# Final RMS norm computed in token columns and spread back through PSUM, with the per-layer embedding stage given its own pool and the output written in smaller chunks

A Trainium2 kernel in Tile, reviewed for correctness before it was run.

## The reference

~~~python
import jax, jax.numpy as jnp
from jax import lax
import numpy as np
D_MODEL = 2048
BATCH = 1
SEQ = 256
DEPTH = 2
N_A_LAYERS = DEPTH // 2
N_B_LAYERS = DEPTH - N_A_LAYERS
PLE_DIM = 256
D_FF = 4 * D_MODEL
HGRN_HEAD_DIM = 128
HGRN_HEADS = D_MODEL // HGRN_HEAD_DIM
HGRN_CHUNK = 16
FOX_HEAD_DIM = 128
FOX_HEADS = D_MODEL // FOX_HEAD_DIM
Q_BLOCK = 128
EPS = 1e-6
kernel_name = "yoco_hgrn2_fox_hybrid"
def rms_norm(x, gain):
    xf = x.astype(jnp.float32)
    y = xf * lax.rsqrt(jnp.mean(xf * xf, axis=-1, keepdims=True) + EPS)
    return (y * gain.astype(jnp.float32)).astype(x.dtype)
def hgrn2_mixer(u, w_in, lb, head_gain, w_out):
    bsz, seq, _ = u.shape
    nc = seq // HGRN_CHUNK
    q, f, i, g = jnp.split(u @ w_in, 4, axis=-1)
    def to_chunks(t):
        t = t.reshape(bsz, nc, HGRN_CHUNK, HGRN_HEADS, HGRN_HEAD_DIM)
        return t.transpose(0, 3, 1, 2, 4).astype(jnp.float32)
    lb_h = lb.astype(jnp.float32).reshape(HGRN_HEADS, 1, 1, HGRN_HEAD_DIM)
    fg = lb_h + (1.0 - lb_h) * jax.nn.sigmoid(to_chunks(f))
    k = 1.0 - fg
    b = jnp.cumsum(jnp.log(fg), axis=3)
    b_last = b[:, :, :, -1:, :]
    qc = jax.nn.silu(to_chunks(q)) * (HGRN_HEAD_DIM ** -0.5)
    v = to_chunks(i)
    q_in = qc * jnp.exp(b)
    k_in = k * jnp.exp(-b)
    k_end = k * jnp.exp(b_last - b)
    causal = jnp.tril(jnp.ones((HGRN_CHUNK, HGRN_CHUNK), dtype=bool))
    att = jnp.where(causal, jnp.einsum('bhncd,bhnsd->bhncs', q_in, k_in), 0.0)
    o_intra = jnp.einsum('bhncs,bhnse->bhnce', att, v)
    def step(state, inp):
        q_n, k_n, v_n, dec_n = inp
        o_n = jnp.einsum('bhcd,bhde->bhce', q_n, state)
        state = dec_n[..., None] * state + jnp.einsum('bhcd,bhce->bhde', k_n, v_n)
        return state, o_n
    xs = (jnp.moveaxis(q_in, 2, 0), jnp.moveaxis(k_end, 2, 0), jnp.moveaxis(v, 2, 0),
          jnp.moveaxis(jnp.exp(b_last[:, :, :, 0, :]), 2, 0))
    init = jnp.zeros((bsz, HGRN_HEADS, HGRN_HEAD_DIM, HGRN_HEAD_DIM), jnp.float32)
    _, o_inter = lax.scan(step, init, xs)
    o = o_intra + jnp.moveaxis(o_inter, 0, 2)
    o = o.transpose(0, 2, 3, 1, 4).reshape(bsz, seq, HGRN_HEADS, HGRN_HEAD_DIM)
    o = o * lax.rsqrt(jnp.mean(o * o, axis=-1, keepdims=True) + EPS) * head_gain.astype(jnp.float32)
    o = o.reshape(bsz, seq, D_MODEL) * jax.nn.silu(g.astype(jnp.float32))
    return o.astype(u.dtype) @ w_out
def shared_kv(stream, kv_norm, w_kvf, b_f):
    bsz, seq, _ = stream.shape
    hk = rms_norm(stream, kv_norm) @ w_kvf
    k = hk[..., :D_MODEL].reshape(bsz, seq, FOX_HEADS, FOX_HEAD_DIM)
    v = hk[..., D_MODEL:2 * D_MODEL].reshape(bsz, seq, FOX_HEADS, FOX_HEAD_DIM)
    f_logit = hk[..., 2 * D_MODEL:].astype(jnp.float32) + b_f.astype(jnp.float32)
    dcum = jnp.cumsum(jax.nn.log_sigmoid(f_logit), axis=1).transpose(0, 2, 1)
    return k, v, dcum
def fox_mixer(u, k, v, dcum, w_q, w_out):
    bsz, seq, _ = u.shape
    q = (u @ w_q).reshape(bsz, seq, FOX_HEADS, FOX_HEAD_DIM) * (FOX_HEAD_DIM ** -0.5)
    outs = []
    for blk in range(seq // Q_BLOCK):
        start, end = blk * Q_BLOCK, (blk + 1) * Q_BLOCK
        logits = jnp.einsum('bqhd,bkhd->bhqk', q[:, start:end], k[:, :end]).astype(jnp.float32)
        logits = logits + dcum[:, :, start:end, None] - dcum[:, :, None, :end]
        causal = jnp.arange(start, end)[:, None] >= jnp.arange(end)[None, :]
        probs = jax.nn.softmax(jnp.where(causal, logits, -jnp.inf), axis=-1)
        outs.append(jnp.einsum('bhqk,bkhd->bqhd', probs.astype(v.dtype), v[:, :end]))
    o = jnp.concatenate(outs, axis=1).reshape(bsz, seq, D_MODEL)
    return o @ w_out
def sq_relu_mlp(u, w_up, w_down):
    hid = jax.nn.relu(u @ w_up)
    return (hid * hid) @ w_down
def setup_inputs(seed: int = 0) -> dict:
    key = jax.random.key(seed)
    ks = jax.random.split(key, 20)
    f32 = jnp.float32
    def dense(k, shape, fan_in):
        return jax.random.normal(k, shape, f32) * (fan_in ** -0.5)
    def gain(k, shape):
        return 1.0 + 0.02 * jax.random.normal(k, shape, f32)
    return {
        "x": jax.random.normal(ks[0], (BATCH, SEQ, D_MODEL), f32),
        "p": jax.random.normal(ks[1], (DEPTH, BATCH, SEQ, PLE_DIM), f32),
        "mix_norm": gain(ks[2], (DEPTH, D_MODEL)),
        "mlp_norm": gain(ks[3], (DEPTH, D_MODEL)),
        "ple_norm": gain(ks[4], (DEPTH, D_MODEL)),
        "w_a_in": dense(ks[5], (N_A_LAYERS, D_MODEL, 4 * D_MODEL), D_MODEL),
        "a_lb_logits": 0.3 * jax.random.normal(ks[6], (N_A_LAYERS + 1, D_MODEL), f32),
        "a_head_gain": gain(ks[7], (N_A_LAYERS, HGRN_HEAD_DIM)),
        "w_a_out": dense(ks[8], (N_A_LAYERS, D_MODEL, D_MODEL), D_MODEL),
        "kv_norm": gain(ks[9], (D_MODEL,)),
        "w_kvf": dense(ks[10], (D_MODEL, 2 * D_MODEL + FOX_HEADS), D_MODEL),
        "b_f": 2.0 + 0.5 * jax.random.normal(ks[11], (FOX_HEADS,), f32),
        "w_b_q": dense(ks[12], (N_B_LAYERS, D_MODEL, D_MODEL), D_MODEL),
        "w_b_out": dense(ks[13], (N_B_LAYERS, D_MODEL, D_MODEL), D_MODEL),
        "w_mlp_up": dense(ks[14], (DEPTH, D_MODEL, D_FF), D_MODEL),
        "w_mlp_down": dense(ks[15], (DEPTH, D_FF, D_MODEL), D_FF),
        "w_ple_gate": dense(ks[16], (DEPTH, D_MODEL, D_MODEL), D_MODEL),
        "w_ple_up": dense(ks[17], (DEPTH, PLE_DIM, D_MODEL), PLE_DIM),
        "final_norm": gain(ks[18], (D_MODEL,)),
    }
def reference(x, p, mix_norm, mlp_norm, ple_norm, w_a_in, a_lb_logits, a_head_gain, w_a_out,
              kv_norm, w_kvf, b_f, w_b_q, w_b_out, w_mlp_up, w_mlp_down, w_ple_gate, w_ple_up,
              final_norm):
    lb_all = jnp.cumsum(jax.nn.softmax(a_lb_logits.astype(jnp.float32), axis=0), axis=0)
    h = x
    k_sh = v_sh = d_sh = None
    for layer in range(DEPTH):
        u = rms_norm(h, mix_norm[layer])
        if layer < N_A_LAYERS:
            h = h + hgrn2_mixer(u, w_a_in[layer], lb_all[layer], a_head_gain[layer], w_a_out[layer])
        else:
            j = layer - N_A_LAYERS
            h = h + fox_mixer(u, k_sh, v_sh, d_sh, w_b_q[j], w_b_out[j])
        h = h + sq_relu_mlp(rms_norm(h, mlp_norm[layer]), w_mlp_up[layer], w_mlp_down[layer])
        gate = jax.nn.sigmoid(rms_norm(h, ple_norm[layer]) @ w_ple_gate[layer])
        h = h + (p[layer].astype(h.dtype) @ w_ple_up[layer]) * gate
        if layer == N_A_LAYERS - 1:
            k_sh, v_sh, d_sh = shared_kv(h, kv_norm, w_kvf, b_f)
    return rms_norm(h, final_norm)
_drawn_inputs = setup_inputs
def setup_inputs(seed=0):
    import zlib
    import numpy as np
    out = dict(_drawn_inputs(seed))
    spreads = {}
    factors = {'mix_norm': 3.406,
     'mlp_norm': 2.716,
     'ple_norm': 8.0,
     'a_head_gain': 4.834,
     'kv_norm': 8.0,
     'final_norm': 2.847}
    for name, (base, spread) in spreads.items():
        noise = np.random.default_rng([zlib.crc32(name.encode()), seed]).standard_normal(out[name].shape)
        drawn = base * np.exp(spread * noise) if base else spread * noise
        out[name] = __import__('jax').numpy.asarray(drawn.astype(out[name].dtype))
    for name, factor in factors.items():
        out[name] = (out[name] * factor).astype(out[name].dtype)
    return out
~~~

## The kernel before

This version passed the check below.

~~~python
from contextlib import ExitStack
import numpy as np
import concourse.bass as bass
import concourse.tile as tile
from concourse import mybir
from concourse._compat import with_exitstack
from concourse.masks import make_identity
F32 = mybir.dt.float32
F32R = mybir.dt.float32r
U32 = mybir.dt.uint32
AF = mybir.ActivationFunctionType
ALU = mybir.AluOpType
AX = mybir.AxisListType
PSUM = bass.MemoryType.PSUM
P = 128
T = 256
D = 2048
KC = D // P
NB = 4
NH = 16
EPS = 1e-6
HSCALE = 128 ** -0.5
BIG = 3.0e38
VC = 416
WARM = 10
G_MIX, G_MLP, G_PLE, G_KV, G_FIN = 0, 2, 4, 6, 7
@with_exitstack
def yoco_kernel(ctx, tc, a, out):
    nc = tc.nc
    base = ctx.enter_context(tc.tile_pool(name="base", bufs=1))
    wp = ctx.enter_context(tc.tile_pool(name="wp", bufs=1))
    dram = ctx.enter_context(tc.tile_pool(name="dram", bufs=1, space=bass.MemoryType.DRAM))
    psm = ctx.enter_context(tc.tile_pool(name="psm", bufs=4, space=PSUM))
    def ctile(shape, name, dt=F32):
        return base.tile(shape, dt, name=name, tag=name)
    eps_t = ctile([P, 1], "eps_t")
    nc.gpsimd.memset(eps_t, EPS)
    scrap = ctile([P, 1], "scrap")
    nc.scalar.activation(scrap, eps_t, AF.Exp)
    ones = ctile([P, P], "ones")
    nc.gpsimd.memset(ones, 1.0)
    warm = psm.tile([P, 2, T], F32, name="warm", tag="mm")
    for _ in range(WARM):
        nc.tensor.matmul(warm[:, 0, :P], ones, ones, start=True, stop=True)
    ident = ctile([P, P], "ident")
    make_identity(nc, ident)
    gains = ctile([P, 8, KC], "gains")
    nc.scalar.dma_start(gains, a["gains"])
    lbl = ctile([P, 2, NH], "lbl")
    nc.gpsimd.dma_start(lbl, a["lb"])
    hgain = ctile([P, 1], "hgain")
    nc.gpsimd.dma_start(hgain, a["head_gain"])
    h = ctile([P, KC, T], "h")
    slot_shape = [P, KC, 2, T]
    def slot(which, name):
        return base.tile(slot_shape, F32R, name=name, tag="slot" + which)
    def load_slab(src, n, parts, before=None):
        raw = wp.tile([P, D], F32, name="raw", tag="raw", bufs=3)
        m = n // parts
        if not before:
            nc.sync.dma_start(raw[:, :n], src)
        got = []
        for i in range(parts):
            r = raw[:, i * m : (i + 1) * m]
            if before:
                before[i]()
                nc.sync.dma_start(r, src[:, i * m : (i + 1) * m])
            hi = wp.tile([P, 1024], F32R, name="whi", tag="whi", bufs=4)
            lo = wp.tile([P, 1024], F32R, name="wlo", tag="wlo", bufs=4)
            nc.scalar.copy(hi[:, :m], r)
            nc.vector.tensor_tensor(lo[:, :m], r, hi[:, :m].bitcast(F32), op=ALU.subtract)
            got.append((hi, lo))
        return got
    def wk(pair, k, lo):
        return pair[lo][:, k * P : (k + 1) * P]
    def mm_tile(src, act, mode3=False, kcs=KC):
        pairs = load_slab(src, kcs * P, 2 if kcs > 8 else 1)
        return mm_split(pairs, act, mode3, kcs)
    def mm_split(pairs, act, mode3=False, kcs=KC, off=0):
        ps = psm.tile([P, 2, T], F32, name="ps", tag="mm")
        for k in range(kcs):
            kk = k + off
            pair, kl = pairs[kk // 8], kk % 8
            st, sp = k == 0, k == kcs - 1
            if mode3:
                o = ps[:, 0, :]
                nc.tensor.matmul(o, wk(pair, kl, 0), act[:, k, 0, :], start=st, stop=False)
                nc.tensor.matmul(o, wk(pair, kl, 0), act[:, k, 1, :], start=False, stop=False)
                nc.tensor.matmul(o, wk(pair, kl, 1), act[:, k, 0, :], start=False, stop=sp)
            else:
                nc.tensor.matmul(ps, wk(pair, kl, 0), act[:, k, :, :], start=st, stop=False, skip_group_check=True)
                nc.tensor.matmul(ps[:, 1, :], wk(pair, kl, 1), act[:, k, 0, :], start=False, stop=sp, skip_group_check=True)
        return ps
    def mm_tokens(src, act, cols, before=None, after=None):
        pst = [psm.tile([P, 512], F32, name=f"pst{t}", tag="mm") for t in range(2)]
        for q in range(4):
            bef = before(q) if before else None
            parts = len(bef) if bef else 2
            pairs = load_slab(src(q), 4 * cols, parts, bef)
            for k in range(4):
                kk, m = 4 * q + k, 4 // parts
                hi, lo = (x[:, k % m * cols : (k % m + 1) * cols] for x in pairs[k // m])
                st, sp = kk == 0, kk == KC - 1
                for t in range(2):
                    o = pst[t][:, :cols]
                    tok = slice(t * P, (t + 1) * P)
                    nc.tensor.matmul(o, act[:, kk, 0, tok], hi, start=st, stop=False)
                    nc.tensor.matmul(o, act[:, kk, 0, tok], lo, start=False, stop=False)
                    nc.tensor.matmul(o, act[:, kk, 1, tok], hi, start=False, stop=sp)
            if after:
                after(q)
        return pst
    def summed(pool, ps, name):
        c = pool.tile([P, T], F32, name="corr", tag="corr", bufs=2)
        nc.scalar.copy(c, ps[:, 1, :])
        t = pool.tile([P, T], F32, name=name, tag="summed", bufs=2)
        nc.vector.tensor_tensor(t, ps[:, 0, :], c, op=ALU.add)
        return t
    class Stats:
        sq = None
        def __init__(self):
            self.acc = base.tile([P, T], F32, name="ssq", tag="ssq", bufs=2)
            self.n = 0
        def add(self, k, last=False):
            if last:
                self.sq = base.tile([P, T], F32, name="sq", tag="sq", bufs=2)
                nc.scalar.activation(self.sq, h[:, k, :], AF.Square)
            elif self.n == 0:
                nc.scalar.activation(self.acc, h[:, k, :], AF.Square)
            else:
                sq = base.tile([P, T], F32, name="sq", tag="sq", bufs=2)
                nc.scalar.activation(sq, h[:, k, :], AF.Square)
                nc.vector.tensor_tensor(self.acc, self.acc, sq, op=ALU.add)
            self.n += 1
        def rstd(self):
            ps = psm.tile([P, 2, T], F32, name="ps_ssq", tag="mm")
            nc.tensor.matmul(ps[:, 0, :], ones, self.acc, start=True, stop=self.sq is None)
            if self.sq is not None:
                nc.tensor.matmul(ps[:, 0, :], ones, self.sq, start=False, stop=True)
            r = base.tile([P, T], F32, name="rstd", tag="rstd", bufs=1)
            nc.scalar.activation(r, ps[:, 0, :], AF.Sqrt, bias=eps_t, scale=1.0 / D)
            nc.vector.reciprocal(r, r)
            return r
        def rstd_both(self, pool, tag):
            ps = pool.tile([P, 2, T], F32, name="ps_ssqt", tag=tag)
            for t in range(2):
                nc.tensor.matmul(ps[:, 1, t : t + 1], self.acc[:, t * P : (t + 1) * P], ones[:, 0:1], start=True, stop=True)
            nc.tensor.matmul(ps[:, 0, :], ones, self.acc, start=True, stop=True)
            r = base.tile([P, T + 2], F32, name="rstd_t", tag="rstd_t", bufs=1)
            nc.scalar.activation(r, ps.rearrange("p a b -> p (a b)")[:, : T + 2], AF.Sqrt, bias=eps_t, scale=1.0 / D)
            nc.vector.reciprocal(r[:, T:], r[:, T:])
            nc.vector.reciprocal(r[:, :T], r[:, :T])
            return r[:, :T], r[:, T:]
    def scaled_split(u, k, g):
        gk = gains[:, g, k : k + 1]
        nc.scalar.activation(u[:, k, 0, :], h[:, k, :], AF.Copy, scale=gk)
        nc.vector.scalar_tensor_tensor(u[:, k, 1, :], h[:, k, :], gk, u[:, k, 0, :].bitcast(F32), op0=ALU.mult, op1=ALU.subtract)
    def plain_split(dst, k, src):
        nc.scalar.copy(dst[:, k, 0, :], src)
        nc.vector.tensor_tensor(dst[:, k, 1, :], src, dst[:, k, 0, :].bitcast(F32), op=ALU.subtract)
    def out_proj(src, act, u, g):
        stats = Stats()
        for n in range(KC):
            ps = mm_tile(src(n), act)
            nc.vector.tensor_tensor(h[:, n, :], ps[:, 0, :], h[:, n, :], op=ALU.add)
            nc.vector.tensor_tensor(h[:, n, :], ps[:, 1, :], h[:, n, :], op=ALU.add)
            scaled_split(u, n, g)
            stats.add(n)
        return stats
    def mlp(layer, u, stats, slots, u2, g2, pool):
        hid = {}
        rs = []
        def up(b):
            hid[b] = slot(slots[b % 2], f"hid{layer}_{b}")
            for n in range(KC):
                ps = mm_tile(a["w_up"][layer, b * KC + n], u)
                if not rs:
                    rs.append(stats.rstd())
                t = summed(pool, ps, "up")
                nc.vector.scalar_tensor_tensor(t, t, 0.0, rs[0], op0=ALU.max, op1=ALU.mult)
                s = pool.tile([P, T], F32, name="hsq", tag="hsq", bufs=2)
                nc.scalar.activation(s, t, AF.Square)
                plain_split(hid[b], n, s)
        st2 = Stats()
        def down(b):
            for n in range(KC):
                ps = mm_tile(a["w_down"][layer, b * KC + n], hid[b])
                nc.vector.tensor_tensor(h[:, n, :], ps[:, 0, :], h[:, n, :], op=ALU.add)
                nc.vector.tensor_tensor(h[:, n, :], ps[:, 1, :], h[:, n, :], op=ALU.add)
                if b == NB - 1:
                    scaled_split(u2(), n, g2)
                    st2.add(n)
        up(0)
        for b in range(1, NB):
            up(b)
            down(b - 1)
        down(NB - 1)
        return st2
    def ple(layer, u, stats, after, pool):
        praw = pool.tile([P, 2, T], F32, name="praw", tag="praw", bufs=1)
        nc.gpsimd.dma_start(praw, a["pT"][layer])
        pt = pool.tile([P, 2, 2, T], F32R, name="pt", tag="pt", bufs=1)
        for k in range(2):
            plain_split(pt, k, praw[:, k, :])
        rstd = None
        wu = None
        for n in range(KC):
            if n % 8 == 0:
                wu = load_slab(a["w_pu"][layer, n // 8], D, 2)
            pu = mm_split(wu, pt, kcs=2, off=2 * (n % 8))
            ut = summed(pool, pu, "pup")
            up = pool.tile([P, T], F32, name="up", tag="up", bufs=2)
            nc.vector.tensor_copy(up, ut)
            last = layer == 1 and n == KC - 1
            ps = mm_tile(a["w_pg"][layer, n], u, last)
            rstd = rstd or stats.rstd()
            if last:
                t = pool.tile([P, T], F32, name="gate", tag="summed", bufs=2)
                nc.vector.tensor_tensor(t, ps[:, 0, :], rstd, op=ALU.mult)
            else:
                t = summed(pool, ps, "gate")
                nc.vector.tensor_tensor(t, t, rstd, op=ALU.mult)
            s = pool.tile([P, T], F32, name="sig", tag="sig", bufs=2)
            nc.scalar.activation(s, t, AF.Sigmoid)
            if last:
                nc.scalar.activation(scrap, s[:, 0:1], AF.Sqrt)
            nc.vector.tensor_tensor(up, up, s, op=ALU.mult)
            nc.vector.tensor_tensor(h[:, n, :], h[:, n, :], up, op=ALU.add)
            after(n)
    lb = ctile([P, NH], "lb")
    omlb = ctile([P, NH], "omlb")
    nomlb = ctile([P, NH], "nomlb")
    lt = ctile([P, 3, NH], "lt")
    nc.vector.tensor_max(lt[:, 0, :], lbl[:, 0, :], lbl[:, 1, :])
    for j in range(2):
        nc.vector.tensor_tensor(lt[:, 1 + j, :], lbl[:, j, :], lt[:, 0, :], op=ALU.subtract)
    nc.scalar.activation(lt[:, 1:3, :], lt[:, 1:3, :], AF.Exp)
    nc.vector.tensor_tensor(lt[:, 0, :], lt[:, 1, :], lt[:, 2, :], op=ALU.add)
    nc.vector.reciprocal(lt[:, 0, :], lt[:, 0, :])
    nc.vector.tensor_tensor(lb, lt[:, 1, :], lt[:, 0, :], op=ALU.mult)
    nc.vector.tensor_scalar(omlb, lb, -1.0, 1.0, op0=ALU.mult, op1=ALU.add)
    nc.vector.tensor_scalar(nomlb, omlb, -1.0, None, op0=ALU.mult)
    u_a = slot("A", "u_a")
    o_a = slot("B", "o_a")
    with tc.tile_pool(name="hg", bufs=2) as hp, tc.tile_pool(name="hps", bufs=1, space=PSUM) as hps:
        mD = hp.tile([P, 2, P], F32, name="mD", bufs=1)
        nc.gpsimd.memset(mD, 0.0)
        for t in range(2):
            for j in range(4):
                blk = mD[32 * j : 32 * j + 32, t, 32 * j : 32 * j + 32]
                nc.gpsimd.memset(blk, 1.0)
                nc.gpsimd.affine_select(blk, blk, pattern=[[1, 32]], compare_op=ALU.is_ge, fill=0.0, base=0, channel_multiplier=-1)
        msel = hp.tile([P, P + 3], F32, name="msel", bufs=1)
        nc.gpsimd.memset(msel, 0.0)
        nc.gpsimd.memset(msel[:, 3:4], 1.0 / P)
        mselr = hp.tile([P, P + 3], F32R, name="mselr", bufs=1)
        nc.vector.tensor_copy(mselr, msel)
        NBF = 2
        d0s, d1s, atts, facs = [], [], [], []
        for i in range(NBF):
            d0s.append(hp.tile([P, 16, 16], F32, name=f"d0_{i}", bufs=1))
            d1 = hp.tile([P, 16, 16], F32, name=f"d1_{i}", bufs=1)
            nc.gpsimd.memset(d1, 0.0)
            d1s.append(d1)
            at = hp.tile([P, 2, P], F32, name=f"att_{i}", bufs=1)
            nc.gpsimd.memset(at, 0.0)
            atts.append(at)
            f = hp.tile([P, 4, 16], F32, name=f"fac_{i}", bufs=1)
            nc.gpsimd.memset(f, 0.0)
            facs.append(f)
        st4 = hp.tile([P, 16], F32, name="st4", bufs=1)
        st8 = hp.tile([P, 16], F32, name="st8", bufs=1)
        for s_, g_ in ((st4, 4), (st8, 8)):
            nc.gpsimd.memset(s_, 0.0)
            nc.gpsimd.memset(s_.rearrange("p (g c) -> p g c", c=g_)[:, :, 0:1], 1.0)
        def ev(x):
            return x.rearrange("p (b e c) -> p b e c", e=2, c=16)[:, :, 0, :]
        def od(x):
            return x.rearrange("p (b e c) -> p b e c", e=2, c=16)[:, :, 1, :]
        def bc(x, n=16):
            return x.unsqueeze(2).broadcast_to([x.shape[0], x.shape[1], n])
        def mixed(t2, e_slot, o_slot, tok):
            p = t2[:, e_slot, tok * P : (tok + 1) * P]
            q = t2[:, o_slot, tok * P : (tok + 1) * P]
            return p, q
        stats = Stats()
        norm = {}
        vs, oss, work = {}, {}, {}
        def load_x(c, n=2):
            def go():
                nc.sync.dma_start(h[:, c : c + n, :], a["xT"][:, c : c + n, :])
                for k in range(c, c + n):
                    scaled_split(u_a, k, G_MIX)
            return go
        def values(grp):
            if grp == 0:
                return mm_tokens(lambda q: a["w_av"][0, q], u_a, 512,
                                 lambda q: [load_x(k, 1) for k in range(4)] if q == 0 else [load_x(4 * q), load_x(4 * q + 2)],
                                 lambda q: [stats.add(k) for k in range(4 * q, 4 * q + 4)])
            return mm_tokens(lambda q: a["w_av"][grp, q], u_a, 512)
        def keep_values(grp, pv):
            if grp == 0:
                norm["f"], norm["t"] = stats.rstd_both(hps, "po")
            v = vs[grp] = hp.tile([P, 2, 512], F32, name="v")
            for t in range(2):
                nc.scalar.activation(v[:, t, :], pv[t], AF.Copy, scale=norm["t"][:, t : t + 1])
        def by16(x):
            return x.rearrange("p (a b) -> p a b", b=16)
        def forget(hd, pv):
            d0, d1, att, fac = (x[hd % NBF] for x in (d0s, d1s, atts, facs))
            ps = mm_tile(a["w_ain"][16 + hd], u_a, True)
            if pv:
                keep_values(hd // 4, pv)
            fz = hp.tile([P, T], F32, name="fz", tag="z")
            nc.vector.tensor_tensor(fz, ps[:, 0, :], norm["f"], op=ALU.mult)
            sg = hp.tile([P, T], F32, name="sg")
            nc.scalar.activation(sg, fz, AF.Sigmoid)
            nc.scalar.activation(d0.rearrange("p a b -> p (a b)"), sg, AF.Identity, scale=omlb[:, hd : hd + 1], bias=lb[:, hd : hd + 1])
            kt = hp.tile([P, T], F32, name="kt", bufs=1)
            nc.scalar.activation(kt, sg, AF.Identity, scale=nomlb[:, hd : hd + 1], bias=omlb[:, hd : hd + 1])
            nc.vector.tensor_copy(d1[:, :, 0:1], d0[:, :, 0:1])
            nc.vector.memset(d0[:, :, 0:1], 0.0)
            c1 = hp.tile([P, T], F32, name="c1")
            nc.vector.tensor_tensor_scan(c1, d0.rearrange("p a b -> p (a b)"), d1.rearrange("p a b -> p (a b)"), 0.0, op0=ALU.mult, op1=ALU.add)
            rc = hp.tile([P, T], F32, name="rc")
            nc.vector.reciprocal(rc, c1)
            dec, rdec = by16(c1)[:, :, 15], by16(rc)[:, :, 15]
            kk = hp.tile([P, 2, T], F32, name="kk")
            nc.vector.tensor_tensor(kk[:, 1, :], kt, rc, op=ALU.mult)
            nc.vector.tensor_tensor(by16(kk[:, 0, :]), by16(kk[:, 1, :]), bc(dec), op=ALU.mult)
            for s_, g_ in ((0, 4), (1, 8)):
                nc.vector.tensor_copy(fac[:, s_, :].rearrange("p (g c) -> p g c", c=g_)[:, :, 1:], dec.rearrange("p (g c) -> p g c", c=g_)[:, :, : g_ - 1])
                nc.vector.tensor_copy(fac[:, 2 + s_, :].rearrange("p (g c) -> p g c", c=g_)[:, :, 1:], dec[:, ::-1].rearrange("p (g c) -> p g c", c=g_)[:, :, : g_ - 1])
            pr = hp.tile([P, 4, 16], F32, name="pr")
            for s_ in range(4):
                nc.vector.tensor_tensor_scan(pr[:, s_, :], fac[:, s_, :], (st4, st8)[s_ % 2], 0.0, op0=ALU.mult, op1=ALU.add)
            work[hd] = (c1, dec, rdec, kk, pr, att)
        def query(hd):
            c1, dec, rdec, kk, pr, att = work[hd]
            ps = mm_tile(a["w_ain"][hd], u_a, True)
            qz = hp.tile([P, T], F32, name="qz", tag="z")
            nc.vector.tensor_tensor(qz, ps[:, 0, :], norm["f"], op=ALU.mult)
            sq = hp.tile([P, T], F32, name="sqg", tag="sg")
            nc.scalar.activation(sq, qz, AF.Sigmoid)
            nc.vector.scalar_tensor_tensor(sq, qz, HSCALE, sq, op0=ALU.mult, op1=ALU.mult)
            qq = hp.tile([P, T], F32, name="qq")
            nc.vector.tensor_tensor(qq, sq, c1, op=ALU.mult)
            xd = hp.tile([P, 2, T], F32, name="xd")
            nc.vector.tensor_tensor(ev(xd[:, 1, :]), ev(qq), bc(rdec[:, 0::2]), op=ALU.mult)
            nc.scalar.copy(od(xd[:, 0, :]), od(kk[:, 1, :]))
            nc.scalar.copy(ev(xd[:, 0, :]), ev(kk[:, 0, :]))
            nc.scalar.copy(od(xd[:, 1, :]), od(qq))
            xl = hp.tile([P, 2, 2, 2, 2, 16], F32, name="xl")
            xk, xq = (xl[:, i].rearrange("p j t e b -> p t j e b") for i in range(2))
            k4 = kk[:, 0, :].rearrange("p (t j c b) -> p t j c b", j=2, c=4, b=16)
            q4 = qq.rearrange("p (t j c b) -> p t j c b", j=2, c=4, b=16)
            d4 = dec.rearrange("p (t j c) -> p t j c", j=2, c=4)
            b4 = [P, 2, 2, 16]
            nc.vector.tensor_tensor(xk[:, :, :, 0, :], k4[:, :, :, 0, :], d4[:, :, :, 1].unsqueeze(3).broadcast_to(b4), op=ALU.mult)
            nc.vector.tensor_tensor(xq[:, :, :, 1, :], q4[:, :, :, 3, :], d4[:, :, :, 2].unsqueeze(3).broadcast_to(b4), op=ALU.mult)
            nc.scalar.copy(xk[:, :, :, 1, :], k4[:, :, :, 1, :])
            nc.scalar.copy(xq[:, :, :, 0, :], q4[:, :, :, 2, :])
            x64 = hp.tile([P, 2, 2, 64], F32, name="x64")
            x128 = hp.tile([P, 2, P], F32, name="x128")
            for t in range(2):
                ls, rs = slice(t * P, t * P + 64), slice(t * P + 64, t * P + P)
                sk = pr[:, 2, ::-1][:, 8 * t : 8 * t + 4]
                pq = pr[:, 0, 8 * t + 4 : 8 * t + 8]
                nc.vector.tensor_tensor(by16(x64[:, 0, t, :]), by16(kk[:, 0, ls]), bc(sk), op=ALU.mult)
                nc.vector.tensor_tensor(by16(x64[:, 1, t, :]), by16(qq[:, rs]), bc(pq), op=ALU.mult)
            nc.vector.tensor_tensor(by16(x128[:, 0, :]), by16(kk[:, 0, :P]), bc(pr[:, 3, ::-1][:, 0:8]), op=ALU.mult)
            nc.vector.tensor_tensor(by16(x128[:, 1, :]), by16(qq[:, P:]), bc(pr[:, 1, 8:16]), op=ALU.mult)
            work[hd] = (xd, xl.rearrange("p w j t e b -> p w (j t e b)"), x64, x128, att)
        def scores(hd):
            xd, xl, x64, x128, att = work[hd]
            pa = hps.tile([P, 3, P], F32, name="pa", tag="pa")
            pb = hps.tile([P, 2, P], F32, name="pb", tag="pb")
            for t in range(2):
                tok = slice(t * P, (t + 1) * P)
                nc.tensor.matmul(pa[:, t, :], xd[:, 0, tok], xd[:, 1, tok], start=True, stop=True)
            nc.tensor.matmul(pa[:, 2, :], xl[:, 0, :], xl[:, 1, :], start=True, stop=True)
            nc.tensor.matmul(pb[:, 0, :], x64[:, 0, :, :], x64[:, 1, :, :], start=True, stop=True)
            nc.tensor.matmul(pb[:, 1, :], x128[:, 0, :], x128[:, 1, :], start=True, stop=True)
            nc.vector.copy_predicated(att, mD.bitcast(U32), pa[:, 0:2, :])
            for t in range(2):
                for j in range(2):
                    m = 64 * j + 32 * t
                    nc.scalar.copy(att[64 * j : 64 * j + 32, t, 64 * j + 32 : 64 * j + 64], pa[m : m + 32, 2, m : m + 32])
                nc.scalar.copy(att[:64, t, 64:], pb[64 * t : 64 * t + 64, 0, 64 * t : 64 * t + 64])
            a128 = hp.tile([P, P], F32, name="a128")
            nc.scalar.copy(a128, pb[:, 1, :])
            work[hd] = (att, a128)
        def outputs(hd):
            att, a128 = work[hd]
            v = vs[hd // 4]
            po = hps.tile([P, T], F32, name="po", tag="po")
            hs = slice(hd % 4 * P, (hd % 4 + 1) * P)
            nc.tensor.matmul(po[:, :P], v[:, 0, hs], att[:, 0, :], start=True, stop=True)
            nc.tensor.matmul(po[:, P:], v[:, 0, hs], a128, start=True, stop=False)
            nc.tensor.matmul(po[:, P:], v[:, 1, hs], att[:, 1, :], start=False, stop=True)
            ob = oss[hd] = hp.tile([P, T], F32, name="ob", bufs=7)
            nc.scalar.activation(ob, po, AF.Copy, scale=hgain)
            o2 = hp.tile([P, T], F32, name="o2", bufs=1)
            nc.scalar.activation(o2, po, AF.Square)
            o2s = hp.tile([P, 1, 2, T], F32R, name="o2s")
            plain_split(o2s, 0, o2)
            work[hd] = o2s
        def squares(hd):
            j = hd % 4
            if j == 0:
                norm["ms"] = hps.tile([P, T], F32, name="ms", tag="ms")
            ms = norm["ms"]
            for i in range(2):
                nc.tensor.matmul(ms, mselr[:, 3 - j : 3 - j + P], work[hd][:, 0, i, :], start=(j == 0 and i == 0), stop=(j == 3 and i == 1))
            if j == 3:
                sd = hp.tile([4, T], F32, name="sd", bufs=1)
                nc.scalar.activation(sd, ms[:4], AF.Sqrt, bias=eps_t[:4])
                nc.vector.reciprocal(sd, sd)
                rows = dram.tile([4, T], F32, name="hnorm", tag="hnorm", bufs=2)
                nc.gpsimd.dma_start(rows, sd)
                rb = hp.tile([P, 4, T], F32, name="rb", bufs=1)
                nc.gpsimd.dma_start(rb, rows.unsqueeze(0).broadcast_to([P, 4, T]))
                for n in range(4):
                    norm[hd - 3 + n] = rb[:, n, :]
        def gate(hd):
            ps = mm_tile(a["w_ain"][48 + hd], u_a, True)
            gz = hp.tile([P, T], F32, name="gz", tag="z")
            nc.vector.tensor_tensor(gz, ps[:, 0, :], norm["f"], op=ALU.mult)
            sl = hp.tile([P, T], F32, name="sl")
            nc.scalar.activation(sl, gz, AF.Sigmoid)
            nc.vector.tensor_tensor(sl, gz, sl, op=ALU.mult)
            nc.vector.tensor_tensor(sl, sl, oss[hd], op=ALU.mult)
            work["g", hd] = sl
        def gate_norm(hd):
            sl = work["g", hd]
            nc.vector.tensor_tensor(sl, sl, norm[hd], op=ALU.mult)
            plain_split(o_a, hd, sl)
        for hd in range(NH):
            forget(hd, values(hd // 4) if hd % 4 == 0 else None)
            if hd > 0:
                if hd > 1:
                    squares(hd - 2)
                scores(hd - 1)
            query(hd)
            if hd > 0:
                outputs(hd - 1)
            if hd % 4 == 1 and hd > 4:
                for n in range(hd - 5, hd - 1 if hd < 12 else hd - 4):
                    gate(n)
                    gate_norm(n)
        gate(9)
        gate_norm(9)
        squares(14)
        scores(15)
        gate(10)
        gate_norm(10)
        outputs(15)
        gate(11)
        gate_norm(11)
        squares(15)
        gate(12)
        for n in range(13, 16):
            gate(n)
            gate_norm(n - 1)
        gate_norm(15)
    late = ctx.enter_context(tc.tile_pool(name="late", bufs=1))
    def slotc(name):
        return late.tile(slot_shape, F32R, name=name, tag="slotC")
    _slot = slot
    def slot(which, name):
        return slotc(name) if which == "C" else _slot(which, name)
    u_m = slot("C", "u_m0")
    stats = out_proj(lambda n: a["w_aout"][n], o_a, u_m, G_MLP + 0)
    def lazy(which, name):
        got = []
        def get():
            if not got:
                got.append(slot(which, name))
            return got[0]
        return get
    up_ = lazy("C", "u_p0")
    mctx = tc.tile_pool(name="mp0", bufs=2)
    mp = mctx.__enter__()
    stats = mlp(0, u_m, stats, "AB", up_, G_PLE + 0, mp)
    u_kv = slot("A", "u_kv")
    u_q = slot("B", "u_q")
    st_kv = Stats()
    def after0(n):
        scaled_split(u_kv, n, G_KV)
        scaled_split(u_q, n, G_MIX + 1)
        st_kv.add(n)
    ple(0, up_(), stats, after0, mp)
    mctx.__exit__(None, None, None)
    o_b = slot("C", "o_b")
    with tc.tile_pool(name="at", bufs=2) as ap, tc.tile_pool(name="aps", bufs=1, space=PSUM) as aps:
        cmask = ap.tile([P, P], F32, name="cmask", bufs=1)
        nc.gpsimd.memset(cmask, BIG)
        nc.gpsimd.affine_select(cmask, cmask, pattern=[[-1, P]], compare_op=ALU.is_ge, fill=-BIG, base=0, channel_multiplier=1)
        tri = ap.tile([P, P], F32, name="tri", bufs=1)
        nc.gpsimd.memset(tri, 1.0)
        nc.gpsimd.affine_select(tri, tri, pattern=[[1, P]], compare_op=ALU.is_ge, fill=0.0, base=0, channel_multiplier=-1)
        bf = ap.tile([P, NH], F32, name="bf", bufs=1)
        nc.gpsimd.dma_start(bf, a["b_f"].broadcast_to([P, NH]))
        vv = ap.tile([P, 2, 5 * VC], F32, name="vv", bufs=1)
        norm = {}
        for g in range(5):
            pv = mm_tokens(lambda q: a["w_vf"][g, q], u_kv, VC)
            if g == 0:
                norm["f"], norm["t"] = st_kv.rstd_both(aps, "pn")
            for t in range(2):
                nc.scalar.activation(vv[:, t, g * VC : (g + 1) * VC], pv[t][:, :VC], AF.Copy, scale=norm["t"][:, t : t + 1])
        rstd = norm["f"]
        fl = ap.tile([P, 2, NH], F32, name="fl", bufs=1)
        nc.vector.tensor_tensor(fl, vv[:, :, D : D + NH], bf.unsqueeze(1).broadcast_to([P, 2, NH]), op=ALU.add)
        fa = ap.tile([P, 2, NH], F32, name="fa", bufs=1)
        nc.vector.tensor_scalar(fa, fl, -1.0, None, op0=ALU.mult)
        nc.vector.tensor_max(fa, fa, fl)
        nc.scalar.activation(fa, fa, AF.Exp, scale=-1.0)
        nc.scalar.activation(fa, fa, AF.Ln, bias=1.0)
        ls = ap.tile([P, 2, NH], F32, name="ls", bufs=1)
        nc.vector.tensor_scalar(ls, fl, 0.0, None, op0=ALU.min)
        nc.vector.tensor_tensor(ls, ls, fa, op=ALU.subtract)
        dt_ = ap.tile([P, 2, NH], F32, name="dt_", bufs=1)
        nd = ap.tile([NH, T], F32, name="nd", bufs=1)
        rows = dram.tile([NH, T], F32, name="dcum", tag="dcum")
        def cumulate():
            pd = psm.tile([P, 2, T], F32, name="pd", tag="mm")
            nc.tensor.matmul(pd[:, 0, 0:16], tri, ls[:, 0, :], start=True, stop=True)
            nc.tensor.matmul(pd[:, 0, 16:32], ones, ls[:, 0, :], start=True, stop=False)
            nc.tensor.matmul(pd[:, 0, 16:32], tri, ls[:, 1, :], start=False, stop=True)
            nc.scalar.copy(dt_.rearrange("p t h -> p (t h)"), pd[:, 0, 0:32])
            pr = psm.tile([P, 2, T], F32, name="pr", tag="mm")
            nc.tensor.matmul(pr[:16, 0, :P], ls[:, 0, :], tri, start=True, stop=True)
            nc.tensor.matmul(pr[:16, 0, P:], ls[:, 0, :], ones, start=True, stop=False)
            nc.tensor.matmul(pr[:16, 0, P:], ls[:, 1, :], tri, start=False, stop=True)
            nc.scalar.activation(nd, pr[:16, 0, :], AF.Copy, scale=-1.0)
            nc.gpsimd.dma_start(rows, nd)
        at = {}
        def key(hd):
            ps = mm_tile(a["w_k"][hd], u_kv, True)
            ks = ap.tile([P, T], F32, name="ksb")
            nc.vector.tensor_tensor(ks, ps[:, 0, :], rstd, op=ALU.mult)
            return ks
        def query(hd, ks):
            ps = mm_tile(a["w_q"][hd], u_q, True)
            qs = ap.tile([P, T], F32, name="qsb")
            nc.vector.scalar_tensor_tensor(qs, ps[:, 0, :], HSCALE, rstd, op0=ALU.mult, op1=ALU.mult)
            at[hd] = (ks, qs)
        def softmax(hd):
            ks, qs = at[hd]
            ns = ap.tile([P, T], F32, name="ns", bufs=2)
            nc.gpsimd.dma_start(ns, rows[hd : hd + 1, :].broadcast_to([P, T]))
            pl = aps.tile([P, 3 * P], F32, name="pl", tag="pl")
            nc.tensor.matmul(pl[:, :P], qs[:, :P], ks[:, :P], start=True, stop=True)
            nc.tensor.matmul(pl[:, P:], qs[:, P:], ks, start=True, stop=True)
            x = ap.tile([P, 3, P], F32, name="x", bufs=1)
            xf = x.rearrange("p a b -> p (a b)")
            nc.vector.scalar_tensor_tensor(xf[:, :P], pl[:, :P], dt_[:, 0, hd : hd + 1], ns[:, :P], op0=ALU.add, op1=ALU.add)
            nc.vector.scalar_tensor_tensor(xf[:, P:], pl[:, P:], dt_[:, 1, hd : hd + 1], ns, op0=ALU.add, op1=ALU.add)
            nc.vector.tensor_tensor(x[:, 0::2, :], x[:, 0::2, :], cmask.unsqueeze(1).broadcast_to([P, 2, P]), op=ALU.min)
            mx = ap.tile([P, 3, 2], F32, name="mx")
            nc.vector.reduce_max(mx[:, 0, 0:1], xf[:, :P], axis=AX.X)
            nc.vector.reduce_max(mx[:, 0, 1:2], xf[:, P:], axis=AX.X)
            nc.vector.tensor_scalar(mx[:, 0, :], mx[:, 0, :], -1.0, None, op0=ALU.mult)
            pe = ap.tile([P, 3, P], F32, name="pe")
            pf = pe.rearrange("p a b -> p (a b)")
            nc.scalar.activation(pf[:, :P], xf[:, :P], AF.Exp, bias=mx[:, 0, 0:1], accum_out=mx[:, 1, 0:1])
            nc.scalar.activation(pf[:, P:], xf[:, P:], AF.Exp, bias=mx[:, 0, 1:2], accum_out=mx[:, 1, 1:2])
            nc.vector.reciprocal(mx[:, 2, :], mx[:, 1, :])
            nc.scalar.activation(pf[:, :P], pf[:, :P], AF.Copy, scale=mx[:, 2, 0:1])
            nc.scalar.activation(pf[:, P:], pf[:, P:], AF.Copy, scale=mx[:, 2, 1:2])
            at[hd] = pe
        def transposes(hd):
            pe = at[hd]
            pt = aps.tile([P, 3, P], F32, name="ptp", tag="ptp")
            for b in range(3):
                nc.tensor.transpose(pt[:, b, :], pe[:, b, :], ident)
            pT = ap.tile([P, 3, P], F32, name="pT", bufs=1)
            nc.scalar.copy(pT, pt)
            at[hd] = pT
        def outputs(hd):
            pT = at[hd]
            po = aps.tile([P, T], F32, name="pob", tag="pob")
            hs = slice(hd * P, (hd + 1) * P)
            nc.tensor.matmul(po[:, :P], vv[:, 0, hs], pT[:, 0, :], start=True, stop=True)
            nc.tensor.matmul(po[:, P:], vv[:, 0, hs], pT[:, 1, :], start=True, stop=False)
            nc.tensor.matmul(po[:, P:], vv[:, 1, hs], pT[:, 2, :], start=False, stop=True)
            nc.scalar.copy(o_b[:, hd, 0, :], po)
            nc.vector.tensor_tensor(o_b[:, hd, 1, :], po, o_b[:, hd, 0, :].bitcast(F32), op=ALU.subtract)
        for hd in range(NH):
            ks = key(hd)
            if hd == 0:
                cumulate()
            else:
                if hd > 1:
                    transposes(hd - 2)
                softmax(hd - 1)
            query(hd, ks)
            if hd > 1:
                outputs(hd - 2)
        softmax(NH - 1)
        for hd in (NH - 2, NH - 1):
            transposes(hd)
            outputs(hd)
    u_m = slot("A", "u_m1")
    stats = out_proj(lambda n: a["w_bout"][n], o_b, u_m, G_MLP + 1)
    up_ = lazy("A", "u_p1")
    mp = ctx.enter_context(tc.tile_pool(name="mp1", bufs=2))
    stats = mlp(1, u_m, stats, "BC", up_, G_PLE + 1, mp)
    st_f = Stats()
    def after1(n):
        st_f.add(n, n == KC - 1)
        nc.scalar.activation(h[:, n, :], h[:, n, :], AF.Copy, scale=gains[:, G_FIN, n : n + 1])
    ple(1, up_(), stats, after1, mp)
    rstd = st_f.rstd()
    k = 0
    for i, n in enumerate((2, 2, 4, 4, 4)):
        part = h[:, k : k + n, :]
        nc.vector.tensor_tensor(part, part, rstd.unsqueeze(1).broadcast_to([P, n, T]), op=ALU.mult)
        (nc.sync, nc.scalar)[i % 2].dma_start(out[:, k : k + n, :], part)
        k += n
def _tiles(w):
    k, n = w.shape
    w = w.reshape(k // D, KC, P, n // P, P)
    return np.ascontiguousarray(w.transpose(0, 3, 2, 1, 4)).reshape(k // D, n // P, P, KC * P)
def _quads(w, cols):
    n = w.shape[1]
    w = w.reshape(4, 4, P, n // cols, cols)
    return np.ascontiguousarray(w.transpose(3, 0, 2, 1, 4)).reshape(n // cols, 4, P, 4 * cols)
def _feat(v):
    v = np.asarray(v).reshape(-1, KC, P)
    return np.ascontiguousarray(v.transpose(2, 0, 1))
def _layout(i):
    i = {k: np.asarray(v) for k, v in i.items()}
    a = {}
    a["xT"] = np.ascontiguousarray(i["x"].reshape(T, KC, P).transpose(2, 1, 0))
    a["pT"] = np.ascontiguousarray(i["p"].reshape(2, T, 2, P).transpose(0, 3, 2, 1))
    a["gains"] = _feat(np.concatenate([i["mix_norm"], i["mlp_norm"], i["ple_norm"], i["kv_norm"][None], i["final_norm"][None]]))
    a["lb"] = _feat(i["a_lb_logits"])
    a["head_gain"] = np.ascontiguousarray(i["a_head_gain"].reshape(1, P).T)
    w = i["w_a_in"][0]
    a["w_ain"] = _tiles(w)[0]
    a["w_av"] = _quads(w[:, 2 * D : 3 * D], 512)
    a["w_aout"] = _tiles(i["w_a_out"][0])[0]
    w = i["w_kvf"]
    a["w_k"] = _tiles(np.ascontiguousarray(w[:, :D]))[0]
    a["w_vf"] = _quads(np.pad(w[:, D:], ((0, 0), (0, 5 * VC - D - NH))), VC)
    a["b_f"] = np.ascontiguousarray(i["b_f"].reshape(1, NH))
    a["w_q"] = _tiles(i["w_b_q"][0])[0]
    a["w_bout"] = _tiles(i["w_b_out"][0])[0]
    a["w_up"] = np.stack([_tiles(i["w_mlp_up"][l])[0] for l in range(2)])
    a["w_down"] = np.stack([_tiles(i["w_mlp_down"][l]).reshape(4 * KC, P, KC * P) for l in range(2)])
    a["w_pg"] = np.stack([_tiles(i["w_ple_gate"][l])[0] for l in range(2)])
    pu = i["w_ple_up"].reshape(2, 2, P, 2, 8, P)
    a["w_pu"] = np.ascontiguousarray(pu.transpose(0, 3, 2, 4, 1, 5)).reshape(2, 2, P, D)
    return a
def kernel(**inputs):
    import concourse.bacc as _bacc
    from concourse.bass_utils import run_bass_kernel_spmd as _run
    nc = _bacc.Bacc("TRN2", target_bir_lowering=False, num_devices=1)
    arrays, args = {}, {}
    for name, v in _layout(inputs).items():
        arrays["in_" + name] = v
        args[name] = nc.dram_tensor("in_" + name, v.shape, mybir.dt.from_np(v.dtype), kind="ExternalInput").ap()
    out = nc.dram_tensor("out_0", (P, KC, T), F32, kind="ExternalOutput").ap()
    with tile.TileContext(nc, schedule_with_timeline_sim=True) as tc:
        yoco_kernel(tc, args, out)
    r = _run(nc, [arrays], core_ids=[0])
    got = r.results[0]["out_0"]
    return np.ascontiguousarray(got.transpose(2, 1, 0)).reshape(1, T, D)
~~~

## The change

The change shortens the tail after the last layer. The last square moves to VectorE, and `rstd_late` sums squares into two per-token columns, so the square root and reciprocal handle two values per partition instead of 256. A diagonal matrix and a matmul with `ones` then spread the result over all partitions in PSUM. The MLP and the gated embedding stage get separate scoped pools, and the final scaling and store run in eight chunks so that the DMAs start earlier.

~~~diff
--- before.py
+++ after.py
@@ -123,9 +123,9 @@
             self.n = 0
         def add(self, k, last=False):
             if last:
                 self.sq = base.tile([P, T], F32, name="sq", tag="sq", bufs=2)
-                nc.scalar.activation(self.sq, h[:, k, :], AF.Square)
+                nc.vector.tensor_tensor(self.sq, h[:, k, :], h[:, k, :], op=ALU.mult)
             elif self.n == 0:
                 nc.scalar.activation(self.acc, h[:, k, :], AF.Square)
             else:
                 sq = base.tile([P, T], F32, name="sq", tag="sq", bufs=2)
@@ -140,8 +140,22 @@
             r = base.tile([P, T], F32, name="rstd", tag="rstd", bufs=1)
             nc.scalar.activation(r, ps[:, 0, :], AF.Sqrt, bias=eps_t, scale=1.0 / D)
             nc.vector.reciprocal(r, r)
             return r
+        def rstd_late(self, pool):
+            ps = psm.tile([P, 2, T], F32, name="ps_ssqc", tag="mm")
+            for x in (self.acc, self.sq):
+                for t in range(2):
+                    nc.tensor.matmul(ps[:, 0, t : t + 1], x[:, t * P : (t + 1) * P], ones[:, 0:1], start=x is self.acc, stop=x is self.sq, skip_group_check=True)
+            r = pool.tile([P, 2], F32, name="rcol", tag="rcol", bufs=1)
+            nc.scalar.activation(r, ps[:, 0, 0:2], AF.Sqrt, bias=eps_t, scale=1.0 / D)
+            nc.vector.reciprocal(r, r)
+            dg = pool.tile([P, 2, P], F32, name="diag", tag="diag", bufs=1)
+            pr = psm.tile([P, 2, T], F32, name="ps_spread", tag="mm")
+            for t in range(2):
+                nc.vector.tensor_scalar(dg[:, t, :], ident, r[:, t : t + 1], None, op0=ALU.mult)
+                nc.tensor.matmul(pr[:, 0, t * P : (t + 1) * P], ones, dg[:, t, :], start=True, stop=True)
+            return pr[:, 0, :]
         def rstd_both(self, pool, tag):
             ps = pool.tile([P, 2, T], F32, name="ps_ssqt", tag=tag)
             for t in range(2):
                 nc.tensor.matmul(ps[:, 1, t : t + 1], self.acc[:, t * P : (t + 1) * P], ones[:, 0:1], start=True, stop=True)
@@ -195,9 +209,12 @@
             up(b)
             down(b - 1)
         down(NB - 1)
         return st2
-    def ple(layer, u, stats, after, pool):
+    def ple(layer, u, stats, after):
+        with tc.tile_pool(name=f"pl{layer}", bufs=2) as pool:
+            ple_in(layer, u, stats, after, pool)
+    def ple_in(layer, u, stats, after, pool):
         praw = pool.tile([P, 2, T], F32, name="praw", tag="praw", bufs=1)
         nc.gpsimd.dma_start(praw, a["pT"][layer])
         pt = pool.tile([P, 2, 2, T], F32R, name="pt", tag="pt", bufs=1)
         for k in range(2):
@@ -478,20 +495,18 @@
                 got.append(slot(which, name))
             return got[0]
         return get
     up_ = lazy("C", "u_p0")
-    mctx = tc.tile_pool(name="mp0", bufs=2)
-    mp = mctx.__enter__()
-    stats = mlp(0, u_m, stats, "AB", up_, G_PLE + 0, mp)
+    with tc.tile_pool(name="mp0", bufs=2) as mp:
+        stats = mlp(0, u_m, stats, "AB", up_, G_PLE + 0, mp)
     u_kv = slot("A", "u_kv")
     u_q = slot("B", "u_q")
     st_kv = Stats()
     def after0(n):
         scaled_split(u_kv, n, G_KV)
         scaled_split(u_q, n, G_MIX + 1)
         st_kv.add(n)
-    ple(0, up_(), stats, after0, mp)
-    mctx.__exit__(None, None, None)
+    ple(0, up_(), stats, after0)
     o_b = slot("C", "o_b")
     with tc.tile_pool(name="at", bufs=2) as ap, tc.tile_pool(name="aps", bufs=1, space=PSUM) as aps:
         cmask = ap.tile([P, P], F32, name="cmask", bufs=1)
         nc.gpsimd.memset(cmask, BIG)
@@ -604,18 +619,18 @@
             outputs(hd)
     u_m = slot("A", "u_m1")
     stats = out_proj(lambda n: a["w_bout"][n], o_b, u_m, G_MLP + 1)
     up_ = lazy("A", "u_p1")
-    mp = ctx.enter_context(tc.tile_pool(name="mp1", bufs=2))
-    stats = mlp(1, u_m, stats, "BC", up_, G_PLE + 1, mp)
+    with tc.tile_pool(name="mp1", bufs=2) as mp:
+        stats = mlp(1, u_m, stats, "BC", up_, G_PLE + 1, mp)
     st_f = Stats()
     def after1(n):
         st_f.add(n, n == KC - 1)
         nc.scalar.activation(h[:, n, :], h[:, n, :], AF.Copy, scale=gains[:, G_FIN, n : n + 1])
-    ple(1, up_(), stats, after1, mp)
-    rstd = st_f.rstd()
+    ple(1, up_(), stats, after1)
+    rstd = st_f.rstd_late(base)
     k = 0
-    for i, n in enumerate((2, 2, 4, 4, 4)):
+    for i, n in enumerate((1, 1, 2, 2, 3, 3, 3, 1)):
         part = h[:, k : k + n, :]
         nc.vector.tensor_tensor(part, part, rstd.unsqueeze(1).broadcast_to([P, n, T]), op=ALU.mult)
         (nc.sync, nc.scalar)[i % 2].dma_start(out[:, k : k + n, :], part)
         k += n
~~~

## The check

The check is the build for the chip, then a run in the instruction-level simulator with its race detector on. The run must end, and the outputs must be finite and agree with the reference within bounds. The ways it can end:

A. it passes
B. a data race: two accesses to the same memory (SBUF, PSUM or DRAM) that nothing orders, a PSUM bank conflict among them
C. a semaphore race: a wait that different increments can meet, or an increment or clear that is not ordered with a wait and can change what the wait sees
D. deadlock or hang: instructions wait on each other for ever, whether the build finds the cycle, the simulator stops, or the run times out
E. NaN or inf turns up in an output or on the way
F. wrong values: finite, but they differ from the reference by more than the check allows
G. a read of memory that was never written or still holds another tile's data, or an access out of bounds
H. the build refuses the kernel: no space, an operand or instruction that the hardware rules do not allow, or a check of the builder such as low-precision accumulation
I. the chip stops the program with an error

## The review, before the run

**Least trusted: the accumulation order in `rstd_late`.** `ps` is `[P, 2, T]` F32, or 2 × 256 × 4 = 2048 bytes, exactly one PSUM bank. Columns `ps[:, 0, 0:1]` and `ps[:, 0, 1:2]` therefore share that bank and all four quadrants. The loop has `x` outside and `t` inside, with `start=x is self.acc`:

1. acc, t=0, start: clears the bank's bits, writes column 0, sets its bit.
2. acc, t=1, start: clears the bank's bits again, including column 0's; writes column 1, sets its bit.
3. sq, t=0, no start: column 0's bit is clear, so the matmul overwrites.
4. sq, t=1, no start: column 1's bit is set, so the matmul adds.

The Trainium skill's PSUM page states this rule: a first matmul clears written-bits over the whole 2 KiB bank on the quadrants it writes. A later matmul without the flag overwrites where the bit is clear, and no error is raised.

Column 0 ends with only the squares of chunk 15, which is 128 of 2048 features. Column 1 is right. For tokens 0–127 the mean square is about 16 times too small, so `rstd` is about 4 times too large and half the output is scaled by about 4. Everything stays finite.

Nothing reorders this into safety. `self.acc` is ready before `self.sq`, and the writes to one bank stay in code order. `skip_group_check=True` silences the check that might have objected. The older code never holds two groups open in one bank: `rstd_both` closes each column with `start=True, stop=True`, `cumulate` runs its groups one after another, and `squares` starts only once.

**Second suspicion: SBUF space.** `rstd_late(base)` adds `rcol` (32 bytes padded) and `diag` (1024) to a pool that lives through the whole kernel.
- By count, padded to 32 bytes, `base` becomes 91,296, `wp` is 57,344, `late` 32,768 and `at` 31,616.
- That totals 213,024 bytes per partition in attention, against 208 KiB = 212,992. The skill's SBUF page gives the usable size only as about 208 KiB.
- During `hg` the total is about 212,320.
- This matters only if tags first used at the end reserve space from the start, and rounding of small tiles decides it. A build refusal is possible but not established.

**Checked and sound**
- Spread: `dg[:, t, :]` is `ident` times `r[:, t]`. With `ones` stationary, output [m, j] is r[j, t], which is the row layout needed. Each half is a closed group, so the second start clears bits only and leaves the first half's data.
- Column layout: `x[:, t*P:(t+1)*P]` is stationary against `ones[:, 0:1]`, the form `rstd_both` already used.
- Final multiply: one PSUM input and one SBUF input. `pr` is fully written before it is read.
- The VectorE square reads `h[:, 15, :]` before the ScalarE gain overwrites it; Tile orders the pair.
- `self.sq` exists: `after1` passes `last` at `n == KC - 1`.
- Chunks 1+1+2+2+3+3+3+1 = 16 cover `h` and `out` exactly.
- Pools: `mp0`, `pl0`, `at`, `mp1` and `pl1` open and close in stack order, and no tile from a closed pool is used later.
- PSUM: `psm` takes 4 banks, and `hps` or `aps` takes 4; unchanged. The two new tiles rotate through tag `mm`.
- Semaphores are all generated, and no slot cycle was found.

A safe form sets start on the first matmul in the bank only, or puts `t` in the outer loop so each column closes before the next opens.

A 0.10, B 0.01, C 0.01, D 0.02, E 0.01, F 0.67, G 0.01, H 0.16, I 0.01

Forecast: F

## The result

The version was refused by the build.

~~~text
ValueError: Not enough space for pool "at" with 30.875 kb per partition, max_allocated=0 in MemoryType.SB. There was 30.6875 kb per partition left
  Pool allocated at kernel.py:510
  line 682, in kernel: yoco_kernel(tc, args, out)
~~~

## The repair

A later version passed the same check. Against the failing version:

~~~diff
--- before.py
+++ after.py
@@ -27,6 +27,7 @@
 @with_exitstack
 def yoco_kernel(ctx, tc, a, out):
     nc = tc.nc
+    big = ctx.enter_context(tc.tile_pool(name="big", bufs=1))
     base = ctx.enter_context(tc.tile_pool(name="base", bufs=1))
     wp = ctx.enter_context(tc.tile_pool(name="wp", bufs=1))
     dram = ctx.enter_context(tc.tile_pool(name="dram", bufs=1, space=bass.MemoryType.DRAM))
@@ -50,10 +51,12 @@
     nc.gpsimd.dma_start(lbl, a["lb"])
     hgain = ctile([P, 1], "hgain")
     nc.gpsimd.dma_start(hgain, a["head_gain"])
-    h = ctile([P, KC, T], "h")
+    h = big.tile([P, KC, T], F32, name="h", tag="h")
     slot_shape = [P, KC, 2, T]
     def slot(which, name):
-        return base.tile(slot_shape, F32R, name=name, tag="slot" + which)
+        off = {"A": 4, "B": 12}[which]
+        t = big.tile([P, KC * 2 * T + 16], F32R, name=name, tag="slot" + which)
+        return t[:, off : off + KC * 2 * T].rearrange("p (k w t) -> p k w t", w=2, t=T)
     def load_slab(src, n, parts, before=None):
         raw = wp.tile([P, D], F32, name="raw", tag="raw", bufs=3)
         m = n // parts
@@ -142,12 +145,13 @@
             nc.vector.reciprocal(r, r)
             return r
         def rstd_late(self, pool):
-            ps = psm.tile([P, 2, T], F32, name="ps_ssqc", tag="mm")
+            ps = [psm.tile([P, 1], F32, name=f"ps_ssqc{t}", tag="mm") for t in range(2)]
             for x in (self.acc, self.sq):
                 for t in range(2):
-                    nc.tensor.matmul(ps[:, 0, t : t + 1], x[:, t * P : (t + 1) * P], ones[:, 0:1], start=x is self.acc, stop=x is self.sq, skip_group_check=True)
+                    nc.tensor.matmul(ps[t], x[:, t * P : (t + 1) * P], ones[:, 0:1], start=x is self.acc, stop=x is self.sq)
             r = pool.tile([P, 2], F32, name="rcol", tag="rcol", bufs=1)
-            nc.scalar.activation(r, ps[:, 0, 0:2], AF.Sqrt, bias=eps_t, scale=1.0 / D)
+            for t in range(2):
+                nc.scalar.activation(r[:, t : t + 1], ps[t], AF.Sqrt, bias=eps_t, scale=1.0 / D)
             nc.vector.reciprocal(r, r)
             dg = pool.tile([P, 2, P], F32, name="diag", tag="diag", bufs=1)
             pr = psm.tile([P, 2, T], F32, name="ps_spread", tag="mm")
@@ -627,7 +631,8 @@
         st_f.add(n, n == KC - 1)
         nc.scalar.activation(h[:, n, :], h[:, n, :], AF.Copy, scale=gains[:, G_FIN, n : n + 1])
     ple(1, up_(), stats, after1)
-    rstd = st_f.rstd_late(base)
+    fin = ctx.enter_context(tc.tile_pool(name="fin", bufs=1))
+    rstd = st_f.rstd_late(fin)
     k = 0
     for i, n in enumerate((1, 1, 2, 2, 3, 3, 3, 1)):
         part = h[:, k : k + n, :]
~~~

## Which parts matter

Each of these was run through the same check:

- only the part of the repair at lines 30 to 30 (from `base = ctx.enter_context(tc.tile_pool(name="base", bufs=1))`) of the failing version: was refused by the build, as before
- only the part of the repair at lines 145 to 150 (from `ps = psm.tile([P, 2, T], F32, name="ps_ssqc", tag="mm")`) of the failing version: was refused by the build, as before
- only the part of the repair at lines 630 to 630 (from `rstd = st_f.rstd_late(base)`) of the failing version: gave wrong values ("output 0 (1, 256, 2048): relative error 2.161e+00 (under 2e-2 is asked for); farthest at (0, 123, 625): -56.27849578857422 for -11.875229835510254")
- the repair without its part at lines 53 to 56 (from `h = ctile([P, KC, T], "h")`) of the failing version: passed the check
- the repair without its part at lines 145 to 150 (from `ps = psm.tile([P, 2, T], F32, name="ps_ssqc", tag="mm")`) of the failing version: gave wrong values ("output 0 (1, 256, 2048): relative error 2.161e+00 (under 2e-2 is asked for); farthest at (0, 123, 625): -56.27849578857422 for -11.875229835510254")
- the repair without its part at lines 630 to 630 (from `rstd = st_f.rstd_late(base)`) of the failing version: was refused by the build, as before

## Why

**The fault.** `rstd = st_f.rstd_late(base)` places two new tiles in the pool `base`:

- `rcol`, `[P, 2]` F32: 8 bytes, padded to 32.
- `diag`, `[P, 2, P]` F32: 1024 bytes.

Together they take 1056 bytes per partition. `base` is opened at the top on `ctx` and stays open to the end. Its tags count against the space when `at` is opened, although `rstd_late` runs only after `at` has closed. The two tiles are never live together with the attention tiles. It is the reservation that does not fit.

**The arithmetic of the message.** The pool `at` needs 30.875 kb, which is 31,616 bytes, and 30.6875 kb, or 31,424 bytes, was left. The shortfall is 192 bytes. Without the 1056 bytes, 32,480 would have been left, so the version before had 864 bytes to spare. 864 − 1056 = −192.

The other open pools are `base` at 91,296 bytes, `wp` at 57,344 and `late` at 32,768, together 181,408. Adding the 31,424 left gives a working budget of 212,832, which is 160 bytes below 208 KiB. What takes those 160 bytes is not shown. The pool `hg` was opened earlier and fitted, because `late` was not yet open.

**What removes it.** The part at line 630 opens `fin` after `ple(1, up_(), stats, after1)` and calls `rstd_late(fin)`. By then `at`, `mp1` and `pl1` have closed, so `rcol` and `diag` can use their space. This cures the refusal. Alone it got the kernel through the build, and the repair without it was refused as before.

**A second fault lay behind the first.** The run with line 630 alone gave wrong values, with relative error 2.161e+00. The cause is the loop in `rstd_late`, where both columns of `ps` share one bank:

1. acc, t=0 starts a group in column 0.
2. acc, t=1 starts again and clears the written-bits of the whole bank.
3. sq, t=0 finds its bit clear and overwrites the sum of column 0.
4. sq, t=1 accumulates correctly.

Tokens 0–127 are then normalised by the squares of one chunk out of sixteen, so they come out about four times too large. The worst element reported, token 123, has -56.27849578857422 for -11.875229835510254, a ratio of about 4.7, in the half predicted. The part at lines 145 to 150 gives each column its own `psm` tile, hence its own bank. It cures this fault: without it the repair gave the same wrong values. Alone it was still refused, since it does not move `rcol` and `diag`.

**What has nothing to do with it.** The repair without lines 53 to 56, the move of `h` and the slots into `big` with padded offsets, passed. Line 30 alone, which only opens `big`, was refused. The two necessary parts are lines 145 to 150 and line 630. Those two without the empty `big` pool are the smallest repair the evidence supports (not run in that exact form). The split into `mp0`, `pl0`, `mp1` and `pl1` and the eight output chunks stayed in the version that passed.

## On a chip

The space fault itself never reaches a chip, because the build makes no program, and by the code the late tiles and the attention tiles are never in use at once. The accumulation fault behind it would do harm: the Trainium skill's PSUM page says a first matmul clears the written-bits of the whole bank on the quadrants it writes, and a later matmul without the flag overwrites where the bit is clear, with no error raised. With the space fault alone mended, a chip would by that rule return half the tokens wrongly scaled.

## The review in hindsight

The review named the cause of the refusal and gave it letter H at 0.16, but forecast F at 0.67. It counted 213,024 bytes against 212,992 and got the size of `at` exactly, 31,616. The step that went wrong was to set that aside: "rounding of small tiles decides it. A build refusal is possible but not established."

Its own numbers pointed to a refusal, though by a narrow margin. Without the 1056 new bytes the sum is 211,968, only 1,024 below the limit it used, so the addition overruns that limit by 32 bytes and any lower one by more. The open question was whether late tags of `base` reserve space from the start. `base` sits on `ctx`, is open around `at`, and gives each tag its own slots, sized to the largest tile of that tag, which pointed to yes.

The order of failures also mattered: a build refusal comes before any value is computed. The accumulation analysis was right, and the run with line 630 alone confirms it, but it was the second failure.

## What to carry to other kernels

When a change adds tiles under new tags to a pool that stays open for the whole kernel, add the padded size of their slots to every inner pool opened meanwhile, even if the tiles are first used after those pools close. Scratch needed only at the end belongs in a pool opened at the end. Check also whether two accumulation groups, each with its own start, stand open at once in one PSUM bank and quadrant: the later start clears the earlier group's bits, and the sums can come out finite and wrong. When a count puts the space over budget, expect the build to refuse before any numerical fault can show.
